# Router ranks and expert totals: PSUM bank placement and the semaphore handshake between tensor and vector engines

A Trainium2 kernel in raw Bass, reviewed for correctness before it was run.

## The reference

~~~python
import jax, jax.numpy as jnp
from jax import lax
import numpy as np
D_MODEL = 1024
BATCH = 1
SEQ = 256
DEPTH = 2
N_EVEN = (DEPTH + 1) // 2
N_ODD = DEPTH // 2
EPS = 1e-6
GRID_W = 64
MEM_LEN = 256
MEM_HEADS = 4
MEM_HEAD_DIM = 64
MEM_WIDTH = MEM_HEADS * MEM_HEAD_DIM
NA_HEADS = 12
NA_HEAD_DIM = 64
NA_WIDTH = NA_HEADS * NA_HEAD_DIM
NA_WIN_ROWS = 8
NA_WIN_COLS = 16
NA_QBLOCK = 16
NA_BAND = 32
GLA_HEADS = 4
GLA_DK = 96
GLA_DV = 192
GLA_KW = GLA_HEADS * GLA_DK
GLA_VW = GLA_HEADS * GLA_DV
GLA_GATE_RANK = 16
GLA_GATE_NORM = 16.0
GLA_CHUNK = 64
D_FF = 2816
N_EXPERTS = 8
TOP_K = 2
D_FF_EXPERT = 3584
MOE_BLOCK = 256
MIX_WIDTH = NA_WIDTH + MEM_WIDTH
EVEN_IN = 3 * NA_WIDTH + MEM_WIDTH
ODD_IN = 2 * GLA_KW + 2 * GLA_VW + 2 * GLA_GATE_RANK + MEM_WIDTH
kernel_name = "hybrid_natten_gla_moe_encoder"
def rms_norm(x, g):
    xf = x.astype(jnp.float32)
    y = xf * lax.rsqrt(jnp.mean(xf * xf, axis=-1, keepdims=True) + EPS)
    return (y * g.astype(jnp.float32)).astype(x.dtype)
def swiglu(x, w_gate, w_up, w_down):
    return (jax.nn.silu(x @ w_gate) * (x @ w_up)) @ w_down
def memory_attention(q, mem_k, mem_v):
    s = jnp.einsum('bthd,bmhd->bhtm', q, mem_k).astype(jnp.float32) * (MEM_HEAD_DIM ** -0.5)
    p = jax.nn.softmax(s, axis=-1).astype(mem_v.dtype)
    o = jnp.einsum('bhtm,bmhd->bthd', p, mem_v)
    return o.reshape(q.shape[0], q.shape[1], MEM_WIDTH)
def neighbourhood_attention(q, k, v, rpb):
    B, T, H, dh = q.shape
    rows = T // GRID_W
    kr = min(NA_WIN_ROWS, rows)
    n_cb = GRID_W // NA_QBLOCK
    qc = np.arange(GRID_W).reshape(n_cb, NA_QBLOCK)
    band0 = np.clip(np.arange(n_cb) * NA_QBLOCK - NA_WIN_COLS // 2, 0, GRID_W - NA_BAND)
    kc = band0[:, None] + np.arange(NA_BAND)[None, :]
    cs = np.clip(qc - NA_WIN_COLS // 2, 0, GRID_W - NA_WIN_COLS)
    col_ok = (kc[:, None, :] >= cs[:, :, None]) & (kc[:, None, :] < cs[:, :, None] + NA_WIN_COLS)
    dc = np.clip(kc[:, None, :] - qc[:, :, None], -(NA_WIN_COLS - 1), NA_WIN_COLS - 1) + NA_WIN_COLS - 1
    col_mask = jnp.asarray(col_ok)
    bias_c = rpb[:, :, dc].astype(jnp.float32)
    kg = k.reshape(B, rows, GRID_W, H, dh)
    vg = v.reshape(B, rows, GRID_W, H, dh)
    qg = jnp.moveaxis(q.reshape(B, rows, n_cb, NA_QBLOCK, H, dh), 1, 0)
    scale = dh ** -0.5
    def row_step(args):
        q_r, r = args
        r0 = jnp.clip(r - kr // 2, 0, rows - kr)
        k_band = lax.dynamic_slice_in_dim(kg, r0, kr, axis=1)[:, :, kc]
        v_band = lax.dynamic_slice_in_dim(vg, r0, kr, axis=1)[:, :, kc]
        dr = r0 + jnp.arange(kr) - r + NA_WIN_ROWS - 1
        bias = jnp.transpose(bias_c[:, dr], (0, 2, 3, 1, 4))
        s = jnp.einsum('bjqhd,bajuhd->bhjqau', q_r, k_band).astype(jnp.float32) * scale + bias[None]
        s = jnp.where(col_mask[None, None, :, :, None, :], s, -jnp.inf)
        shp = s.shape
        p = jax.nn.softmax(s.reshape(shp[0], shp[1], shp[2], shp[3], kr * NA_BAND), axis=-1)
        p = p.reshape(shp).astype(v_band.dtype)
        return jnp.einsum('bhjqau,bajuhd->bjqhd', p, v_band)
    o = lax.map(row_step, (qg, jnp.arange(rows)))
    return jnp.moveaxis(o, 0, 1).reshape(B, T, H * dh)
def gla_direction(q, k, v, g, include_diag):
    C = q.shape[3]
    b = jnp.cumsum(g, axis=3)
    b_last = b[:, :, :, -1:, :]
    q_t = q * jnp.exp(b)
    k_t = k * jnp.exp(-b)
    mask = jnp.asarray(np.tril(np.ones((C, C), dtype=bool), 0 if include_diag else -1))
    a = jnp.where(mask, jnp.einsum('bhncd,bhnsd->bhncs', q_t, k_t), 0.0)
    o_intra = jnp.einsum('bhncs,bhnsv->bhncv', a, v)
    ds = jnp.einsum('bhncd,bhncv->bhndv', k * jnp.exp(b_last - b), v)
    decay = jnp.exp(b_last[:, :, :, 0, :])
    def step(s, inp):
        d_n, ds_n = inp
        return d_n[..., None] * s + ds_n, s
    s0 = jnp.zeros(ds.shape[:2] + ds.shape[3:], jnp.float32)
    _, s_in = lax.scan(step, s0, (jnp.moveaxis(decay, 2, 0), jnp.moveaxis(ds, 2, 0)))
    s_in = jnp.moveaxis(s_in, 0, 2)
    return o_intra + jnp.einsum('bhncd,bhndv->bhncv', q_t, s_in)
def gla_mixer(q, k, v, gk_f, gk_b, gate, g_norm):
    B, T, H, _ = q.shape
    n = T // GLA_CHUNK
    def to_chunks(a):
        return jnp.transpose(a.reshape(B, n, GLA_CHUNK, H, a.shape[-1]), (0, 3, 1, 2, 4)).astype(jnp.float32)
    def from_chunks(a):
        return jnp.transpose(a, (0, 2, 3, 1, 4)).reshape(B, T, H, a.shape[-1])
    def flip(a):
        return a[:, ::-1]
    qs = q * (GLA_DK ** -0.5)
    fwd = gla_direction(to_chunks(qs), to_chunks(k), to_chunks(v), to_chunks(gk_f), True)
    bwd = gla_direction(to_chunks(flip(qs)), to_chunks(flip(k)), to_chunks(flip(v)), to_chunks(flip(gk_b)), False)
    o = from_chunks(fwd) + flip(from_chunks(bwd))
    o = o * lax.rsqrt(jnp.mean(o * o, axis=-1, keepdims=True) + EPS) * g_norm.astype(jnp.float32)
    o = o.reshape(B, T, GLA_VW) * jax.nn.silu(gate.astype(jnp.float32))
    return o.astype(q.dtype)
def moe_swiglu(x, w_router, w_gate, w_up, w_down):
    B, T, D = x.shape
    xf = x.reshape(-1, D)
    n = xf.shape[0]
    logits = (xf @ w_router).astype(jnp.float32)
    top_val, top_idx = lax.top_k(logits, TOP_K)
    weights = jax.nn.softmax(top_val, axis=-1)
    e_flat = top_idx.reshape(-1)
    tok_flat = jnp.repeat(jnp.arange(n), TOP_K)
    w_flat = weights.reshape(-1)
    order = jnp.argsort(e_flat)
    e_s, tok_s, w_s = e_flat[order], tok_flat[order], w_flat[order]
    counts = jnp.bincount(e_flat, length=N_EXPERTS)
    start = jnp.cumsum(counts) - counts
    padded = (counts + MOE_BLOCK - 1) // MOE_BLOCK * MOE_BLOCK
    pend = jnp.cumsum(padded)
    pstart = pend - padded
    dest = pstart[e_s] + jnp.arange(n * TOP_K) - start[e_s]
    cap = n * TOP_K + N_EXPERTS * MOE_BLOCK
    n_blocks = cap // MOE_BLOCK
    x_pad = jnp.zeros((cap, D), x.dtype).at[dest].set(xf[tok_s])
    block_expert = jnp.clip(jnp.searchsorted(pend, jnp.arange(n_blocks) * MOE_BLOCK, side='right'), 0, N_EXPERTS - 1)
    def expert_block(args):
        xb, e = args
        return swiglu(xb, w_gate[e], w_up[e], w_down[e])
    y_pad = lax.map(expert_block, (x_pad.reshape(n_blocks, MOE_BLOCK, D), block_expert)).reshape(cap, D)
    y = y_pad[dest] * w_s[:, None].astype(x.dtype)
    return jax.ops.segment_sum(y, tok_s, num_segments=n).reshape(B, T, D)
def setup_inputs(seed: int = 0) -> dict:
    key = jax.random.key(seed)
    ks = iter(jax.random.split(key, 32))
    D = D_MODEL
    def nrm(shape, scale):
        return scale * jax.random.normal(next(ks), shape, jnp.float32)
    def gain(shape):
        return 1.0 + nrm(shape, 0.02)
    return {
        "x": nrm((BATCH, SEQ, D), 1.0),
        "mem": nrm((BATCH, MEM_LEN, D), 1.0),
        "even_norm1": gain((N_EVEN, D)),
        "even_w_in": nrm((N_EVEN, D, EVEN_IN), D ** -0.5),
        "even_rpb": nrm((N_EVEN, NA_HEADS, 2 * NA_WIN_ROWS - 1, 2 * NA_WIN_COLS - 1), 0.2),
        "even_w_out": nrm((N_EVEN, MIX_WIDTH, D), MIX_WIDTH ** -0.5),
        "even_norm2": gain((N_EVEN, D)),
        "even_w_gate": nrm((N_EVEN, D, D_FF), D ** -0.5),
        "even_w_up": nrm((N_EVEN, D, D_FF), D ** -0.5),
        "even_w_down": nrm((N_EVEN, D_FF, D), D_FF ** -0.5),
        "odd_norm1": gain((N_ODD, D)),
        "odd_w_in": nrm((N_ODD, D, ODD_IN), D ** -0.5),
        "odd_w_gk_fwd": nrm((N_ODD, GLA_GATE_RANK, GLA_KW), GLA_GATE_RANK ** -0.5),
        "odd_b_gk_fwd": nrm((N_ODD, GLA_KW), 0.1),
        "odd_w_gk_bwd": nrm((N_ODD, GLA_GATE_RANK, GLA_KW), GLA_GATE_RANK ** -0.5),
        "odd_b_gk_bwd": nrm((N_ODD, GLA_KW), 0.1),
        "odd_g_norm": gain((N_ODD, GLA_DV)),
        "odd_w_out": nrm((N_ODD, MIX_WIDTH, D), MIX_WIDTH ** -0.5),
        "odd_norm2": gain((N_ODD, D)),
        "odd_w_router": nrm((N_ODD, D, N_EXPERTS), D ** -0.5),
        "odd_w_gate": nrm((N_ODD, N_EXPERTS, D, D_FF_EXPERT), D ** -0.5),
        "odd_w_up": nrm((N_ODD, N_EXPERTS, D, D_FF_EXPERT), D ** -0.5),
        "odd_w_down": nrm((N_ODD, N_EXPERTS, D_FF_EXPERT, D), D_FF_EXPERT ** -0.5),
        "mem_norm": gain((D,)),
        "w_mem_kv": nrm((D, 2 * MEM_WIDTH), D ** -0.5),
        "final_norm": gain((D,)),
    }
def reference(x, mem, even_norm1, even_w_in, even_rpb, even_w_out, even_norm2, even_w_gate, even_w_up,
              even_w_down, odd_norm1, odd_w_in, odd_w_gk_fwd, odd_b_gk_fwd, odd_w_gk_bwd, odd_b_gk_bwd,
              odd_g_norm, odd_w_out, odd_norm2, odd_w_router, odd_w_gate, odd_w_up, odd_w_down,
              mem_norm, w_mem_kv, final_norm):
    B, T, _ = x.shape
    M = mem.shape[1]
    mem_kv = (rms_norm(mem, mem_norm) @ w_mem_kv).reshape(B, M, 2, MEM_HEADS, MEM_HEAD_DIM)
    mem_k, mem_v = mem_kv[:, :, 0], mem_kv[:, :, 1]
    h = x
    for i in range(DEPTH):
        j = i // 2
        if i % 2 == 0:
            u = rms_norm(h, even_norm1[j])
            q, k, v, qm = jnp.split(u @ even_w_in[j], [NA_WIDTH, 2 * NA_WIDTH, 3 * NA_WIDTH], axis=-1)
            mix = neighbourhood_attention(q.reshape(B, T, NA_HEADS, NA_HEAD_DIM),
                                          k.reshape(B, T, NA_HEADS, NA_HEAD_DIM),
                                          v.reshape(B, T, NA_HEADS, NA_HEAD_DIM), even_rpb[j])
            mo = memory_attention(qm.reshape(B, T, MEM_HEADS, MEM_HEAD_DIM), mem_k, mem_v)
            h = h + jnp.concatenate([mix, mo], axis=-1) @ even_w_out[j]
            h = h + swiglu(rms_norm(h, even_norm2[j]), even_w_gate[j], even_w_up[j], even_w_down[j])
        else:
            u = rms_norm(h, odd_norm1[j])
            splits = [GLA_KW, 2 * GLA_KW, 2 * GLA_KW + GLA_VW, 2 * GLA_KW + 2 * GLA_VW,
                      2 * GLA_KW + 2 * GLA_VW + GLA_GATE_RANK, 2 * GLA_KW + 2 * GLA_VW + 2 * GLA_GATE_RANK]
            q, k, v, g, zf, zb, qm = jnp.split(u @ odd_w_in[j], splits, axis=-1)
            gk_f = jax.nn.log_sigmoid((zf @ odd_w_gk_fwd[j] + odd_b_gk_fwd[j]).astype(jnp.float32)) / GLA_GATE_NORM
            gk_b = jax.nn.log_sigmoid((zb @ odd_w_gk_bwd[j] + odd_b_gk_bwd[j]).astype(jnp.float32)) / GLA_GATE_NORM
            mix = gla_mixer(q.reshape(B, T, GLA_HEADS, GLA_DK), k.reshape(B, T, GLA_HEADS, GLA_DK),
                            v.reshape(B, T, GLA_HEADS, GLA_DV),
                            gk_f.reshape(B, T, GLA_HEADS, GLA_DK), gk_b.reshape(B, T, GLA_HEADS, GLA_DK),
                            g, odd_g_norm[j])
            mo = memory_attention(qm.reshape(B, T, MEM_HEADS, MEM_HEAD_DIM), mem_k, mem_v)
            h = h + jnp.concatenate([mix, mo], axis=-1) @ odd_w_out[j]
            h = h + moe_swiglu(rms_norm(h, odd_norm2[j]), odd_w_router[j], odd_w_gate[j], odd_w_up[j], odd_w_down[j])
    return rms_norm(h, final_norm)
_drawn_inputs = setup_inputs
def setup_inputs(seed=0):
    import zlib
    import numpy as np
    out = dict(_drawn_inputs(seed))
    spreads = {}
    factors = {'even_norm1': 2.964,
     'odd_b_gk_fwd': 17.678,
     'mem_norm': 8.0,
     'final_norm': 21.973,
     'even_norm2': 5.982,
     'odd_w_gk_fwd': 7.024,
     'odd_w_gk_bwd': 8.0,
     'odd_b_gk_bwd': 8.0,
     'odd_g_norm': 59.508,
     'odd_norm2': 8.0,
     'odd_norm1': 2.762}
    for name, (base, spread) in spreads.items():
        noise = np.random.default_rng([zlib.crc32(name.encode()), seed]).standard_normal(out[name].shape)
        drawn = base * np.exp(spread * noise) if base else spread * noise
        out[name] = __import__('jax').numpy.asarray(drawn.astype(out[name].dtype))
    for name, factor in factors.items():
        out[name] = (out[name] * factor).astype(out[name].dtype)
    return out
~~~

## The kernel before

This version passed the check below.

Parts that the change does not touch are left out, as marked.

~~~python
from contextlib import ExitStack
import concourse.bass as bass
from concourse import mybir
ALU = mybir.AluOpType
ACT = mybir.ActivationFunctionType
F32 = mybir.dt.float32
F32R = mybir.dt.float32r
I32 = mybir.dt.int32
AX_X = mybir.AxisListType.X
P = 128
D = 1024
T = 256
TT = T // P
KD = D // P
EPS = 1e-6
HEAD = 64
NA_HEADS, MEM_HEADS = 12, 4
GRID_W = 64
ROWS = T // GRID_W
RPB_R, RPB_C = 15, 31
SHIFT_W = 3 * GRID_W - 1
DR0 = 5
NDR = 6
GH, DK, DV = 4, 96, 192
KW, VW = GH * DK, GH * DV
CH = 64
NCH = T // CH
RANK = 16
D_FF = 2816
E = 8
FE = 3584
NEG = -1e30
RAW = 6
CUT = 3
SLOT = 2048
FF_W = 256
FF_N = D_FF // FF_W
FC = 512
NC = FE // FC
UNIT_SLOTS = 6 * NC
HALF = SLOT // 2
RAW_PLACES, ARENA_PLACES = 2 * RAW, 8
PLACES = RAW_PLACES + ARENA_PLACES + 1
MOE_AHEAD = PLACES // 2
MOE_SEMS = 14
assert 2 * UNIT_SLOTS % PLACES == 0 and UNIT_SLOTS % MOE_SEMS == 0 and MOE_SEMS > MOE_AHEAD
MAX_UNITS = E + 3
UCOLS = MAX_UNITS + 1
# ... lines 49 to 51 left out
S_FF = S_OUT0 + N_OUT
S_IN1 = S_FF + N_FF
S_OUT1 = S_IN1 + N_IN1
S_MOE = S_OUT1 + N_OUT
IN1_COLS = [(0, KW), (KW, KW)] + [(2 * KW + 384 * i, 384) for i in range(4)] + [(2 * KW + 2 * VW, 2 * RANK + 256)]
BY_TOKEN = [(t, n) for t in range(TT) for n in range(2)]
BY_HALF = [(t, n) for n in range(2) for t in range(TT)]
BIAS_A, BIAS_B, BIAS_GROUPS = 4, 6, -(-GRID_W // 7)
# ... lines 60 to 82 left out
def shape_constants(np):
    i = np.arange(P)[:, None]
    j = np.arange(P)[None, :]
    same = (i // CH) == (j // CH)
    col = {}
# ... lines 88 to 96 left out
    put("strict_b", (same & (i > j)) * 1.0)
    put("before", (i < j) * 1.0)
    put("ones", np.ones((P, P)))
    put("iota", np.broadcast_to(np.arange(P), (P, P)))
    c = np.arange(P) % GRID_W
    start = np.clip(c - 8, 0, GRID_W - 16)[:, None]
    cc = np.arange(GRID_W)[None, :]
    put("col_mask", np.where((cc >= start) & (cc < start + 16), 0.0, NEG))
    x, dc = np.arange(SHIFT_W)[None, :], np.arange(RPB_C)[:, None]
    shifts = np.zeros((2, 2, 32, SHIFT_W), np.float32)
    shifts[:, 0, :RPB_C] = x + dc == 78
# ... lines 108 to 115 left out
def build(nc, col, tables, shifts, x, mem, gains, rpb, gate_aug, g_norm, router, mem_kv, even_in, even_out,
          even_gate, even_up, even_down, odd_in, odd_out, exp_gate, exp_up, exp_down, out):
    with ExitStack() as ctx:
        def sb(name, shape, dt=F32):
            return ctx.enter_context(nc.sbuf_tensor(name, shape, dt))
        def sem(name):
            return ctx.enter_context(nc.semaphore(name))
        ps = ctx.enter_context(nc.psum_tensor("ps", [P, 8, 512], F32))
# ... lines 124 to 146 left out
        ARENA = 13464
# ... lines 148 to 226 left out
        def by_expert():
            return take(TT * E).rearrange("p (t e) -> p t e", t=TT)
        r_logit, r_cand, r_one1, r_one2, r_rest, r_mask = (by_expert() for _ in range(6))
        r_m1, r_m2, r_idx, r_gap, r_gap_exp, r_w1, r_w2 = (take(TT) for _ in range(7))
        r_over, r_number = take(E), take(E)
        r_sel = take(3 * E).rearrange("p (j e) -> p j e", j=3)
        r_prod = take(3 * E).rearrange("p (j e) -> p j e", j=3)
# ... lines 234 to 273 left out
        dve_own = sem("dve_own")
        logitsT_done, logitsT_copied, logits_done, gap_ready, gap_exp, masks_ready, ranks_done, units_ready = (
            sem("logitsT_done"), sem("logitsT_copied"), sem("logits_done"), sem("gap_ready"), sem("gap_exp"), sem("masks_ready"),
            sem("ranks_done"), sem("units_ready"))
        silu_ready, hid_ready, hid_turned, hT_hi_ready, hT_lo_ready = (
            sem("silu_ready"), sem("hid_ready"), sem("hid_turned"), sem("hT_hi_ready"), sem("hT_lo_ready"))
# ... lines 280 to 287 left out
        def _(sp):
# ... lines 289 to 336 left out
            for c in range(2):
                halves(S_OUT1 + 2 * c, odd_out, 512 * c, 512)
            def expert_loads(base, e, count=UNIT_SLOTS, first_unit=False):
                wg, wu, wd = (w[bass.ds(e, 1)].rearrange("e (k p) f -> p (e k) f", p=P)
                              for w in (exp_gate, exp_up, exp_down))
# ... lines 342 to 348 left out
                for j in range(count):
# ... lines 350 to 357 left out
                    k = src[j].shape[1] // len(pieces)
                    for i, (_, dst) in enumerate(pieces):
                        sp.dma_start(dst.rearrange("p (k n) -> p k n", k=k),
                                     src[j][:, k * i:k * (i + 1), :]).then_inc(moe_land[j % MOE_SEMS], 16)
            expert_loads(0, 0, first_unit=True)
            with sp.Fori(1, E) as u:
                expert_loads(u * UNIT_SLOTS, u)
# ... lines 365 to 377 left out
        def _(act):
# ... lines 379 to 394 left out
            def mean_squares(i, src, pieces):
                for t, n in pieces:
                    cols = slice(512 * n, 512 * (n + 1))
                    act.activation(xn[:, t, cols], src[:, t, cols], ACT.Square, scale=float(D) ** -0.5,
                                   accum_out=ss[:, TT * i + t, n:n + 1]).then_inc(sumsq_ready, 1)
            def turned_high(i):
# ... lines 401 to 437 left out
            for c in range(5):
# ... lines 439 to 445 left out
                for i in range(2):
                    b = 4 * ((c + 1) % 2) + i
                    if c < 3:
                        dst, src = qkT[:, 4 * c + i, :], ps[:, b, 0:T]
                    elif c == 3:
                        dst, src = v0[:, 0, 256 * i:256 * (i + 1)], ps[:, b, 0:256]
                    else:
                        dst, src = v0[:, i, 512:768], ps[:, b, 0:256]
                    act.activation(dst, src, ACT.Copy).then_inc(in0_copied_a, 1)
            attention(0, 16, s_a, pT_a, range(1, 19))
            def norm_after_out(i, slot0, added):
# ... lines 457 to 479 left out
            for i in (0, 2):
                act.activation(qg[0:DK, i, :], ps[0:DK, 4 + i, 0:T], ACT.Copy,
                               scale=float(DK) ** -0.5).then_inc(in1_copied_a, 1)
            products(S_IN1 + 3)
            for i in (0, 2):
# ... lines 485 to 517 left out
            for d in (1, 0):
                for dst, sign in ((qe, 1.0), (ke, -1.0)):
                    act.activation(dst[0:DK, d].rearrange("p (n c) -> p n c", c=CH), cum_ps(d), ACT.Exp,
                                   scale=sign).then_inc(exps_done, 1)
                act.activation(decay[0:DK, d], blast[0:DK, d], ACT.Exp).then_inc(decay_ready, 1)
# ... lines 523 to 635 left out
        def _(dve):
            cut = [0]
            own = [0]
            def mark(ins):
                ins.then_inc(dve_own, 1)
                own[0] += 1
# ... lines 642 to 669 left out
            def attention(first, n, s, pairs0, steps):
                for step in steps:
                    if step < n:
# ... lines 673 to 676 left out
                        for t in range(2):
                            src = ps[:, score_bank(i), T * t:T * (t + 1)]
                            if i < NA_HEADS:
                                x0 = i * NDR + 2 - 2 * t
                                mark(dve.scalar_tensor_tensor(
                                    s[:, i % 3, t, :], src, float(HEAD) ** -0.5,
                                    bias[:, x0:x0 + ROWS, :].rearrange("p x c -> p (x c)"), ALU.mult, ALU.add))
                            else:
                                mark(dve.tensor_scalar(s[:, i % 3, t, :], src, float(HEAD) ** -0.5, None, ALU.mult))
                        settle()
                        dve.tensor_reduce(stat[:, i, :, 0], s[:, i % 3], AX_X, ALU.max,
                                          negate=True).then_inc(scores_max, 1)
                    if 1 <= step <= n:
                        i = first + step - 1
                        dve.wait_ge(probs_exp, 2 * i + 2)
                        mark(dve.reciprocal(stat[:, i, :, 2], stat[:, i, :, 1]))
                        settle()
                        for t in range(2):
                            dve.tensor_scalar(s[:, i % 3, t, :], s[:, i % 3, t, :], stat[:, i, t, 2:3], None,
                                              ALU.mult).then_inc(probs_ready, 1)
                    if step >= 5 and step % 2 == 1:
# ... lines 698 to 744 left out
            for c in range(5):
# ... lines 746 to 752 left out
                for i in (2, 3):
                    b = 4 * ((c + 1) % 2) + i
                    if c < 3:
                        dst, src = qkT[:, 4 * c + i, :], ps[:, b, 0:T]
                    elif c == 3:
                        dst, src = v0[:, 1, 256 * (i - 2):256 * (i - 1)], ps[:, b, 0:256]
                    else:
                        dst, src = qkT[:, 12 + i - 2, :], ps[:, b, 0:T]
                    dve.tensor_copy(dst, src).then_inc(in0_copied_v, 1)
            attention(0, 16, s_a, 0, range(1, 20))
            add_out(S_OUT0, 0, 2)
# ... lines 764 to 786 left out
            for i in (1, 3):
                dve.tensor_scalar(qg[0:DK, i, :], ps[0:DK, 4 + i, 0:T], float(DK) ** -0.5, None,
                                  ALU.mult).then_inc(in1_copied_v, 1)
            products(S_IN1 + 3)
# ... lines 791 to 825 left out
            for d in (1, 0):
                for x, (dst, src) in enumerate(((qe, qg), (ke, kg))):
                    dve.wait_ge(exps_done, 2 * (1 - d) + x + 1)
                    dve.tensor_tensor(dst[0:DK, d], dst[0:DK, d], src[0:DK].rearrange("p h t -> p (h t)"),
                                      ALU.mult).then_inc(qk_ready, 1)
            def o_norm(i):
# ... lines 832 to 840 left out
            for i in range(GH):
# ... lines 842 to 845 left out
                for d in range(2):
                    mark(dve.tensor_copy(st[0:DK, d, 0, :], STATE_PS(d, 0)))
                for k in (1, 2):
                    settle()
                    for d in range(2):
# ... lines 851 to 854 left out
                        if k == 1:
                            mark(ins)
                        else:
                            ins.then_inc(states_ready, 1)
# ... lines 859 to 878 left out
                    o_norm(i - 1)
            for b in range(3):
                if b == 2:
                    o_norm(GH - 1)
                dve.wait_ge(mix_hi, 10 + b + 1)
                dve.tensor_tensor(xt_lo[:, 2 * b:2 * b + 2, :], ps[:, b, :].rearrange("p (k t) -> p k t", k=2),
                                  xt_hi[:, 2 * b:2 * b + 2, :].bitcast(F32), ALU.subtract).then_inc(mix_lo, 1)
            add_out(S_OUT1, 2, 0)
            norm(4, h)
            turned_low(4)
            low_to(S_MOE - 2 + CUT)
            i8 = iota[:, 0:E]
            def over_t(a, n=E):
                return a.unsqueeze(1).broadcast_to([P, TT, n])
            def over_e(a):
                return a.unsqueeze(2).broadcast_to([P, TT, E])
            def first_of_largest(src, m, cand, idx, onehot):
                mark(dve.tensor_reduce(m, src, AX_X, ALU.max))
                settle()
                mark(dve.tensor_tensor(cand, src, over_e(m), ALU.is_equal))
                settle()
                mark(dve.scalar_tensor_tensor(cand, cand, -100.0, over_t(i8), ALU.mult, ALU.add))
                settle()
                mark(dve.tensor_reduce(idx, cand, AX_X, ALU.min))
                settle()
                mark(dve.tensor_tensor(onehot, cand, over_e(idx), ALU.is_equal))
                settle()
            dve.wait_ge(logitsT_done, 1)
            dve.tensor_copy(r_logitT[0:E], ps[0:E, 0, 0:T]).then_inc(logitsT_copied, 1)
            dve.wait_ge(logits_done, 1)
            mark(dve.tensor_copy(r_logit, ps[:, 0, 0:TT * E].rearrange("p (t e) -> p t e", t=TT)))
            settle()
            first_of_largest(r_logit, r_m1, r_cand, r_idx, r_one1)
            mark(dve.scalar_tensor_tensor(r_rest, r_one1, NEG, r_logit, ALU.mult, ALU.add))
            settle()
            first_of_largest(r_rest, r_m2, r_cand, r_idx, r_one2)
            dve.tensor_tensor(r_gap, r_m2, r_m1, ALU.subtract).then_inc(gap_ready, 1)
            dve.tensor_tensor(r_mask, r_one1, r_one2, ALU.add).then_inc(masks_ready, 1)
            mark(dve.memset(u_slot, -1.0))
            mark(dve.memset(u_wt, 0.0))
            dve.wait_ge(gap_exp, 1)
            mark(dve.tensor_scalar(r_w1, r_gap_exp, 1.0, None, ALU.add))
            settle()
            mark(dve.reciprocal(r_w1, r_w1))
            settle()
            mark(dve.tensor_tensor(r_w2, r_gap_exp, r_w1, ALU.mult))
            settle()
            mark(dve.tensor_tensor(r_one1, r_one1, over_e(r_w1), ALU.mult))
            mark(dve.tensor_tensor(r_one2, r_one2, over_e(r_w2), ALU.mult))
            settle()
            mark(dve.tensor_tensor(u_wt[:, :, 0:E], r_one1, r_one2, ALU.add))
            dve.wait_ge(ranks_done, 1)
            dve.wait_ge(masks_ready, 1)
            mark(dve.scalar_tensor_tensor(r_cand, ps[:, 1, 0:TT * E].rearrange("p (t e) -> p t e", t=TT), 1.0,
                                          r_mask, ALU.add, ALU.mult))
            settle()
            mark(dve.tensor_scalar(u_slot[:, :, 0:E], r_cand, -1.0, None, ALU.add))
            def build_picks(v):
                for t in range(TT):
                    dve.tensor_scalar(pick[:, t, :], iota, u_slot[:, t, bass.ds(v, 1)], None,
                                      ALU.is_equal).then_inc(pick_ready, 1)
            def gather_low(v):
                for b in range(2):
                    dve.wait_ge(gx_hi_ready, v * 2 + (b + 1))
                    dve.tensor_tensor(gx_lo[:, 4 * b:4 * b + 4, :],
                                      ps[:, 2 + b, :].rearrange("p (k t) -> p k t", k=4),
                                      gx_hi[:, 4 * b:4 * b + 4, :].bitcast(F32), ALU.subtract
                                      ).then_inc(gx_lo_ready, 1)
            settle()
            build_picks(0)
            mark(dve.tensor_scalar(r_over, ps[:, 1, TT * E:TT * E + E], float(P), None, ALU.is_gt))
            settle()
            mark(dve.tensor_tensor_scan(r_number, const("ones")[:, 0:E], r_over, 0.0, ALU.mult, ALU.add))
            settle()
            for j in range(3):
                mark(dve.scalar_tensor_tensor(r_sel[:, j, :], r_number, float(j + 1), r_over,
                                              ALU.is_equal, ALU.mult))
            settle()
            for dst, vals, off in ([(unit_f[:, 1:4], i8, 0.0)]
                                   + [(u_slot[:, t, E:E + 3], u_slot[:, t, 0:E], -float(P)) for t in range(TT)]
                                   + [(u_wt[:, t, E:E + 3], u_wt[:, t, 0:E], 0.0) for t in range(TT)]):
                mark(dve.tensor_tensor(r_prod, r_sel, vals.unsqueeze(1).broadcast_to([P, 3, E]), ALU.mult))
                settle()
                mark(dve.tensor_reduce(r_sum, r_prod, AX_X, ALU.add))
                settle()
                mark(dve.tensor_scalar(dst, r_sum, off, None, ALU.add))
                settle()
            mark(dve.tensor_copy(unit_f[:, 0:1], r_number[:, E - 1:E]))
            settle()
            dve.tensor_copy(unit_i[:], unit_f).then_inc(units_ready, 1)
            gather_low(0)
            dve.wait_ge(units_ready, 1)
            n_more = dve.value_load(unit_i[0:1, 0:1], min_val=0, max_val=3)
            with dve.Fori(0, n_more + E) as u:
                done = [CUT - 1]
                def low_unit(last):
                    while done[0] <= last:
                        n = S_MOE + done[0]
                        dve.wait_ge(hi_ready, u * UNIT_SLOTS + (n + 1))
                        for at, src in moe_raw(done[0]):
                            cols = slice(at, at + src.shape[1])
                            ins = dve.tensor_tensor(w_lo[:, n % CUT, cols], src,
                                                    w_hi[:, n % CUT, cols].bitcast(F32), ALU.subtract)
                        ins.then_inc(lo_ready, 1)
                        done[0] += 1
                def unit_products(j):
                    low_unit(j + CUT)
                    dve.wait_ge(slot_done, u * UNIT_SLOTS + (S_MOE + j + 1))
                def hT_low(i):
                    dve.wait_ge(hT_hi_ready, u * NC + (i + 1))
                    dve.tensor_tensor(hT_lo[:, i % 2, :], ps[:, 4, :], hT_hi[:, i % 2, :].bitcast(F32),
                                      ALU.subtract).then_inc(hT_lo_ready, 1)
                low_unit(CUT - 1)
                for c in range(NC):
                    if c >= 1:
                        low_unit(moe_slot("gate", c, 1) + CUT)
                        hT_low(c - 1)
                    unit_products(moe_slot("up", c, 1))
                    dve.wait_ge(silu_ready, u * NC + (c + 1))
                    dve.tensor_tensor(hid[:, c % 2, :], silu_sb[:, c % 2, :], ps[:, 2 * (c % 2) + 1, :],
                                      ALU.mult).then_inc(hid_ready, 1)
                    if c == 5:
                        dve.wait_ge(pick_turned, u + 1)
                        build_picks(u + 1)
                low_unit(UNIT_SLOTS - 1)
                hT_low(NC - 1)
                low_unit(moe_slot("down", NC - 2, 1) + CUT)
                gather_low(u + 1)
                for n in range(2):
                    k = slice(4 * n, 4 * n + 4)
                    dve.wait_ge(y_hi_ready, u * 2 + (n + 1))
                    dve.tensor_tensor(y_lo[:, k, :], ps[:, 5 + n, :].rearrange("p (k t) -> p k t", k=4),
                                      y_hi[:, k, :].bitcast(F32), ALU.subtract).then_inc(y_lo_ready, 1)
                for q, (t, n) in enumerate(BY_HALF):
                    hs = h[:, t, 512 * n:512 * (n + 1)]
                    dve.wait_ge(scattered, u * 4 + (q + 1))
                    dve.scalar_tensor_tensor(hs, ps[:, q, :], u_wt[:, t, bass.ds(u, 1)], hs, ALU.mult, ALU.add
                                             ).then_inc(h_added, 1)
                low_unit(UNIT_SLOTS - 2 + CUT)
            norm(5, h)
        @block.tensor
        def _(pe):
            def mul3(dst, a, b, start, stop):
                pe.matmul(dst, a[0], b[0], start=start, stop=False)
                pe.matmul(dst, a[0], b[1], start=False, stop=False)
                return pe.matmul(dst, a[1], b[0], start=False, stop=stop)
            def slot(n, k):
                w = slot_width(n)
                return [a[:, n % CUT, 0:w].rearrange("p (k n) -> p k n", k=k) for a in (w_hi, w_lo)]
            def part(pair, *idx):
                return [a[(slice(None),) + idx] for a in pair]
            xt = (xt_hi, xt_lo)
            hT = (hT_hi, hT_lo)
            def turn(i):
                for t in range(TT):
                    for k in range(KD):
# ... lines 1035 to 1038 left out
                        if t == 1 and k % 2 == 1:
                            ins.then_inc(turned, 1)
            def project(n0, groups, fresh=None, bank_done=None, halves=range(2), before_last=None):
                for half in halves:
                    n = n0 + half
                    w = slot(n, 4)
                    pe.wait_ge(lo_ready, n + 1)
                    if fresh is not None:
                        pe.wait_ge(*fresh[half])
                    for g, (dst, form, tok, cols) in enumerate(groups):
                        if before_last is not None and half == 0 and g == len(groups) - 1:
                            before_last()
                        for k4 in range(4):
# ... lines 1052 to 1054 left out
                            if form == "by token":
                                a, b = b, a
                            ins = mul3(dst, a, b, k == 0, k == KD - 1)
                        if bank_done is not None and half == 1 and g < len(groups) - 1:
                            ins.then_inc(bank_done, 1)
                    ins.then_inc(slot_done, 1)
# ... lines 1061 to 1064 left out
            def attention(first, n, pT, q_of, k_of, v_of, pairs0, steps):
                ahead = 1 if first == 0 else 0
                for step in steps:
                    if step < n:
# ... lines 1069 to 1073 left out
                        for t in range(TT):
                            ins = pe.matmul(ps[:, score_bank(i), T * t:T * (t + 1)], q_of(i)[r, tok[t]], k_of(i)[r, :],
                                            start=True, stop=True)
                        ins.then_inc(scores_done, 1)
                    if 2 + ahead <= step < n + 2 + ahead:
# ... lines 1079 to 1101 left out
            def bias_products(g0, g1):
                for g in range(g0, g1):
                    if g >= 2:
                        pe.wait_ge(bias_ready, g - 1)
                    for cc in range(min(7, GRID_W - 7 * g)):
                        c = 7 * g + cc
                        ins = pe.matmul(ps[:, 6 + g % 2, 72 * cc:72 * cc + 72], shift_r[:, 63 - c:191 - c], rp_cut,
                                        start=True, stop=True)
                    ins.then_inc(bias_mm, 1)
            pe.wait_ge(tables_in, 16)
# ... lines 1112 to 1128 left out
            for c in range(5):
# ... lines 1130 to 1138 left out
                else:
                    gs = [(ps[:, b + t, 0:256], "by token", tok[t], slice(0, 256)) for t in range(TT)]
                    gs += [(ps[:, b + 2 + i, 0:T], "by feature", all_t, slice(256 + P * i, 256 + P * (i + 1)))
                           for i in range(2)]
                project(S_IN0 + 2 * c, gs, fresh=norm_halves(1) if c == 0 else None, halves=range(1) if c == 4 else range(2))
            pe.wait_ge(in0_copied_a, 8)
            pe.wait_ge(in0_copied_v, 8)
# ... lines 1146 to 1149 left out
            attention(*attention0, range(2, 20))
            def project_out(slot0, first_bank, fresh, before_last=None):
                for c in range(2):
                    project(slot0 + 2 * c, [(out_ps(first_bank, c, t), "by token", tok[t], slice(0, 512))
                                            for t in range(TT)], fresh=fresh if c == 0 else None,
                            bank_done=out_bank, before_last=before_last if c == 0 else None)
            project_out(S_OUT0, 2, [(mix_lo, 4), (mix_lo, 8)])
            turn(2)
# ... lines 1158 to 1190 left out
            for part_i, b0 in ((0, 4), (1, 0)):
                project(S_IN1 + 2 * part_i,
                        [(ps[0:DK, b0 + i, 0:T], "by feature", all_t, slice(DK * i, DK * (i + 1)))
                         for i in range(GH)], fresh=norm_halves(3) if part_i == 0 else None)
            for c in range(4):
                b0 = (4 + 2 * c) % 8
# ... lines 1197 to 1208 left out
            for d in range(2):
                for t in range(TT):
                    ins = pe.matmul(ps[0:RANK, 4, T * d + P * t:T * d + P * (t + 1)],
                                    z_sb[:, t, RANK * d:RANK * (d + 1)], ident, start=True, stop=True)
            ins.then_inc(zT_done, 1)
            attention1 = (16, 4, pT_b, lambda i: qm1[:, (i - 16) // 2, :], lambda i: mkT[:, (i - 16) // 2, :],
# ... lines 1215 to 1218 left out
            for i in range(4):
                d, t = i // 2, i % 2
                pe.matmul(ps[:, 4 + i, 0:KW], zT[0:RANK + 1, d, tok[t]], gk_w[0:RANK + 1, KW * d:KW * (d + 1)],
                          start=True, stop=True).then_inc(gate_done, 1)
            attention(*attention1, range(2, 4))
            pe.wait_ge(gate_ready, 4)
            for i in range(4):
# ... lines 1226 to 1231 left out
                for hh in range(2):
                    hd = 2 * (i % 2) + hh
                    for t in range(TT):
                        ins = pe.matmul(ps[0:DK, 6 - 2 * d + i % 2, T * hh + P * t:T * hh + P * (t + 1)],
                                        glog[:, d, t, DK * hd:DK * (hd + 1)], tri, start=True, stop=True)
                ins.then_inc(cum_done, 1)
            for i in range(4):
# ... lines 1239 to 1244 left out
            def state_products(i):
                for d in range(2):
                    for k in range(3):
                        n = k if d == 0 else 3 - k
                        r = slice(CH * (n % 2), CH * (n % 2) + CH)
                        ins = pe.matmul(STATE_PS(d, k), kdt[r, d, n // 2, DK * i:DK * (i + 1)],
                                        v1[r, n // 2, DV * i:DV * (i + 1)], start=True, stop=True)
                ins.then_inc(state_done, 1)
            def chunk_products(i):
                for t in range(TT):
                    for d in range(2):
                        for half in range(2):
                            o = T * i + P * t + CH * half
                            c0 = P * d + CH * t
                            ins = pe.matmul(ps[CH * half:CH * half + CH, 3 + i % 2, c0:c0 + CH],
                                            ke[0:DK, d, o:o + CH], qe[0:DK, d, o:o + CH], start=True, stop=True)
                ins.then_inc(at_done, 1)
            def turn_heads(b):
                pe.wait_ge(o_ready, TT * (b + 2))
                for k in (2 * b, 2 * b + 1):
                    for t in range(TT):
                        o = T * (k % 2) + P * t
                        ins = pe.transpose(ps[:, b, o:o + P], o1[:, t, P * k:P * (k + 1)], ident)
                ins.then_inc(o_turned, 1)
            pe.wait_ge(kdt_ready, 4)
            state_products(0)
            pe.wait_ge(qk_ready, 4)
            chunk_products(0)
            for i in range(GH):
                if i + 1 < GH:
                    if i >= 1:
                        pe.wait_ge(at_ready, 4 * i)
                    chunk_products(i + 1)
                    pe.wait_ge(states_ready, 2 * (i + 1))
                    state_products(i + 1)
                pe.wait_ge(states_ready, 2 * (i + 1))
                pe.wait_ge(at_ready, 4 * (i + 1))
                if i == GH - 1:
                    turn_heads(0)
                if i >= 2:
                    pe.wait_ge(o_ready, TT * (i - 1))
                for t in range(TT):
                    c0 = DV * t
                    pe.matmul(ps[:, 6 + i % 2, c0:c0 + DV], at[:, i % 2, t, :], v1[:, t, DV * i:DV * (i + 1)],
                              start=True, stop=False, skip_group_check=True)
                    for d in range(2):
                        for half in range(2):
                            n = 2 * t + half
                            o = T * i + CH * n
                            k = n - 1 if d == 0 else 2 - n
                            if 0 <= k <= 2:
                                ins = pe.matmul(ps[CH * half:CH * half + CH, 6 + i % 2, c0:c0 + DV],
                                                qe[0:DK, d, o:o + CH], state_bufs[i % 2][0:DK, d, k, :],
                                                start=False, stop=True, skip_group_check=True)
                ins.then_inc(o_done, 1)
            turn_heads(1)
            project_out(S_OUT1, 0, [(mix_lo, 12), (mix_lo, 13)], before_last=lambda: turn_heads(2))
            turn(4)
            pe.wait_ge(rt_cut, 2)
            pe.wait_ge(xt_hi_ready, 20)
            for k in range(KD):
                if k % 2 == 0:
                    pe.wait_ge(xt_lo_ready, 16 + k // 2 + 1)
                ins = mul3(ps[0:E, 0, 0:T], part((rt_hi, rt_lo), k), part(xt, k), k == 0, k == KD - 1)
            ins.then_inc(logitsT_done, 1)
            pe.wait_ge(logitsT_copied, 1)
            for t in range(TT):
                ins = pe.transpose(ps[:, 0, E * t:E * (t + 1)], r_logitT[0:E, tok[t]], ident[0:E, 0:E])
            ins.then_inc(logits_done, 1)
            pe.wait_ge(masks_ready, 1)
            before, ones = const("before"), const("ones")
            pe.matmul(ps[:, 1, 0:E], before, r_mask[:, 0, :], start=True, stop=True)
            for dst, second in ((slice(E, 2 * E), before), (slice(2 * E, 3 * E), ones)):
                pe.matmul(ps[:, 1, dst], ones, r_mask[:, 0, :], start=True, stop=False)
                ins = pe.matmul(ps[:, 1, dst], second, r_mask[:, 1, :], start=False, stop=True)
            ins.then_inc(ranks_done, 1)
            def gather(v):
                pe.wait_ge(pick_ready, v * 2 + 2)
                for b in range(2):
                    for k in range(4 * b, 4 * b + 4):
                        for t in range(TT):
                            ins = pe.matmul(ps[:, 2 + b, P * (k % 4):P * (k % 4 + 1)], xn[:, t, P * k:P * (k + 1)],
                                            pick[:, t, :], start=(t == 0), stop=(t == 1))
                    ins.then_inc(gathered, 1)
            gather(0)
            pe.wait_ge(units_ready, 1)
            n_more = pe.value_load(unit_i[0:1, 0:1], min_val=0, max_val=3)
            gx = (gx_hi, gx_lo)
            with pe.Fori(0, n_more + E) as u:
                def cut_slot(j, k):
                    pe.wait_ge(lo_ready, u * UNIT_SLOTS + (S_MOE + j + 1))
                    return [a[:, (S_MOE + j) % CUT, :].rearrange("p (k n) -> p k n", k=k) for a in (w_hi, w_lo)]
                def hidden(kind, c):
                    for half in range(2):
                        if kind == "gate" and c == 0:
                            pe.wait_ge(gx_lo_ready, u * 2 + (half + 1))
                        w = cut_slot(moe_slot(kind, c, half), 4)
                        for k4 in range(4):
                            k = 4 * half + k4
                            ins = mul3(ps[:, 2 * (c % 2) + (kind == "up"), :], part(gx, k), part(w, k4),
                                       k == 0, k == KD - 1)
                        ins.then_inc(slot_done, 1)
                def turn_hidden(i):
                    pe.wait_ge(hid_ready, u * NC + (i + 1))
                    if i >= 1:
                        pe.wait_ge(hT_lo_ready, u * NC + i)
                    for j in range(4):
                        ins = pe.transpose(ps[:, 4, P * j:P * (j + 1)], hid[:, i % 2, P * j:P * (j + 1)], ident)
                    ins.then_inc(hid_turned, 1)
                def down(i):
                    pe.wait_ge(hT_lo_ready, u * NC + (i + 1))
                    for half in range(2):
                        w = cut_slot(moe_slot("down", i, half), 2)
                        for n in range(2):
                            for k2 in range(2):
                                j = 2 * half + k2
                                ins = mul3(ps[:, 5 + n, :], part(hT, i % 2, slice(P * j, P * (j + 1))),
                                           part(w, k2, slice(512 * n, 512 * (n + 1))),
                                           i == 0 and j == 0, i == NC - 1 and j == 3)
                            if i == NC - 1 and half == 1 and n == 0:
                                ins.then_inc(y_half, 1)
                        ins.then_inc(slot_done, 1)
                for c in range(NC):
                    if c >= 2:
                        pe.wait_ge(silu_ready, u * NC + (c - 1))
                    hidden("gate", c)
                    if c >= 1:
                        turn_hidden(c - 1)
                    if c >= 2:
                        pe.wait_ge(hid_ready, u * NC + (c - 1))
                    hidden("up", c)
                    if c >= 1:
                        down(c - 1)
                    if c == 3:
                        for t in range(TT):
                            ins = pe.transpose(ps[:, 7, P * t:P * (t + 1)], pick[:, t, :], ident)
                        ins.then_inc(pick_turned, 1)
                turn_hidden(NC - 1)
                gather(u + 1)
                down(NC - 1)
                pe.wait_ge(pickT_ready, u + 1)
                for q, (t, n) in enumerate(BY_HALF):
                    pe.wait_ge(y_lo_ready, u * 2 + (n + 1))
                    if q == 2:
                        pe.wait_ge(gx_lo_ready, u * 2 + 4)
                    for y in (y_hi, y_lo):
# ... lines 1391 to 1394 left out
def kernel(**inputs):
# ... lines 1396 to 1400 left out
    arrays = {
# ... lines 1402 to 1408 left out
        "gate_aug": np.concatenate([
            np.concatenate([a["odd_w_gk_fwd"][0], a["odd_w_gk_bwd"][0]], 1),
            np.concatenate([a["odd_b_gk_fwd"][0], a["odd_b_gk_bwd"][0]])[None, :]], 0),
        "g_norm": a["odd_g_norm"],
        "router": a["odd_w_router"][0],
# ... lines 1414 to 1424 left out
    }
    nc = bacc.Bacc("TRN2", target_bir_lowering=False, num_devices=1)
    args = [nc.dram_tensor(n, v.shape, mybir.dt.from_np(v.dtype), kind="ExternalInput").ap()
            for n, v in arrays.items()]
    args.append(nc.dram_tensor("out", (T, D), F32, kind="ExternalOutput").ap())
# ... lines 1430 to 1433 left out
~~~

## The change

The router's rank sums and its per-expert token totals now go to different PSUM banks: ranks stay in bank 1, totals move to bank 0. Each finished sum increments `ranks_done`, so the vector engine can start computing slots and building the first unit's picks as soon as the ranks are complete, while the tensor engine is still summing the totals. The vector engine waits for the second increment just before it compares the totals with 128.

~~~diff
--- before.py
+++ after.py
@@ -945,9 +945,10 @@
                                       gx_hi[:, 4 * b:4 * b + 4, :].bitcast(F32), ALU.subtract
                                       ).then_inc(gx_lo_ready, 1)
             settle()
             build_picks(0)
-            mark(dve.tensor_scalar(r_over, ps[:, 1, TT * E:TT * E + E], float(P), None, ALU.is_gt))
+            dve.wait_ge(ranks_done, 2)
+            mark(dve.tensor_scalar(r_over, ps[:, 0, 0:E], float(P), None, ALU.is_gt))
             settle()
             mark(dve.tensor_tensor_scan(r_number, const("ones")[:, 0:E], r_over, 0.0, ALU.mult, ALU.add))
             settle()
             for j in range(3):
@@ -1313,12 +1314,11 @@
             ins.then_inc(logits_done, 1)
             pe.wait_ge(masks_ready, 1)
             before, ones = const("before"), const("ones")
             pe.matmul(ps[:, 1, 0:E], before, r_mask[:, 0, :], start=True, stop=True)
-            for dst, second in ((slice(E, 2 * E), before), (slice(2 * E, 3 * E), ones)):
-                pe.matmul(ps[:, 1, dst], ones, r_mask[:, 0, :], start=True, stop=False)
-                ins = pe.matmul(ps[:, 1, dst], second, r_mask[:, 1, :], start=False, stop=True)
-            ins.then_inc(ranks_done, 1)
+            for dst, second in ((ps[:, 1, E:2 * E], before), (ps[:, 0, 0:E], ones)):
+                pe.matmul(dst, ones, r_mask[:, 0, :], start=True, stop=False)
+                pe.matmul(dst, second, r_mask[:, 1, :], start=False, stop=True).then_inc(ranks_done, 1)
             def gather(v):
                 pe.wait_ge(pick_ready, v * 2 + 2)
                 for b in range(2):
                     for k in range(4 * b, 4 * b + 4):
~~~

## The check

The check is the build for the chip, then a run in the instruction-level simulator with its race detector on. The run must end, and the outputs must be finite and agree with the reference within bounds. The ways it can end:

A. it passes
B. a data race: two accesses to the same memory (SBUF, PSUM or DRAM) that nothing orders, a PSUM bank conflict among them
C. a semaphore race: a wait that different increments can meet, or an increment or clear that is not ordered with a wait and can change what the wait sees
D. deadlock or hang: instructions wait on each other for ever, whether the build finds the cycle, the simulator stops, or the run times out
E. NaN or inf turns up in an output or on the way
F. wrong values: finite, but they differ from the reference by more than the check allows
G. a read of memory that was never written or still holds another tile's data, or an access out of bounds
H. the build refuses the kernel: no space, an operand or instruction that the hardware rules do not allow, or a check of the builder such as low-precision accumulation
I. the chip stops the program with an error

## The review, before the run

**Bank 0, write after earlier reads.** Bank 0 held first the transposed logits and then the logits. The vector engine reads them through `r_logitT` (increments `logitsT_copied`, on which the PE waits) and through `mark(dve.tensor_copy(r_logit, ps[:, 0, 0:TT * E]...))`. That copy is marked and followed by `settle()`, and the chain down to `r_mask` runs after it. `r_mask` increments `masks_ready`, and `pe.wait_ge(masks_ready, 1)` precedes the rank matmuls. The new write to `ps[:, 0, 0:E]` is therefore ordered after both reads. The last writers of bank 0 are on the PE itself.

**Bank 0, read before reuse.** The next writer is `hidden("gate", 0)` at trip 0, which writes bank `2 * (0 % 2) + 0 = 0`. Before that loop the PE executes `pe.wait_ge(units_ready, 1)`. The `r_over` read is marked and settled, and `units_ready` comes from `unit_i`, at the end of the settled chain. The reuse is safe. `gather(0)` comes between and uses only banks 2 and 3.

**Bank 1.** The ranks are `0:E` and `E:2E`. The first increment sits on the last of the three matmuls that write them, and matmuls finish in program order, so `ranks_done >= 1` covers all 16 columns that `r_cand` reads. The PE does not touch bank 1 again until `hidden("up", 0)`, also behind `units_ready`.

**Overlap of the engines.** After the first increment the PE may be writing the totals while the vector engine reads the ranks. The PSUM page of the Trainium skill says two engines on one bank and quadrant at once collide even at disjoint columns. This was the main suspicion: an early increment with the totals still in bank 1 would have been a conflict. The totals are now in bank 0 and the concurrent read is in bank 1, so the banks differ. The bank 0 read is behind `dve.wait_ge(ranks_done, 2)`.

**Semaphore counts.** The loop has two entries, so there are two increments. Both are from the PE, in order, outside any dynamic loop. The waits are 1 and then 2, on the vector engine. Value 1 can only mean the rank pair, and value 2 only the totals. Several ordered increments from one engine with intermediate waits is the pattern already used by `gate_done` and `gathered`. An unseen waiter on `ranks_done >= 1` in the omitted scalar-engine code would now be released earlier; the visible handshakes give it no reason to exist.

**Deadlock.** Between the first and second increment the PE waits for nothing. `gather(0)` waits for `pick_ready` 2, which `build_picks(0)` supplies before the new vector wait. Neither side waits on the other in a circle.

**Accumulation flags.** Each pair opens with `start=True` and closes with `stop=True`. The totals' start clears the written-bits of bank 0, where no group is open. The rank groups in bank 1 are closed and unaffected. The second matmul adds onto the columns the first one wrote.

**Values and shapes.** The totals are `ones·mask0 + ones·mask1` as before, an `[P, E]` result on all 128 partitions. The reader's slice moves from `TT * E : TT * E + E` in bank 1 to `0:E` in bank 0, matching the writer. All eight columns are written before the read, so no stale logits remain there. Operand dtypes are unchanged, and the vector instruction takes a single PSUM input.

**Other paths.** Removing the trailing `ins.then_inc` drops no signal, because both remaining calls carry their own. `gather` assigns its own `ins`. The picks of `build_picks(0)` depend only on `u_slot` columns `0:E`, which are settled before it.

The place that deserves least trust is the reuse of bank 0 between the logits copy and the first gate product. Both ends are closed, by `masks_ready` and `units_ready`.

Chances: A 94%, B 2%, C 1%, D 0.5%, E 0.5%, F 1%, G 0.5%, H 0.5%, I 0%.

Forecast: A

## The result

The version passed the check.

## Which parts matter

Each of these was run through the same check:

- the change without its part at lines 949 to 949 (from `mark(dve.tensor_scalar(r_over, ps[:, 1, TT * E:TT * E + E], float(P), `) of the kernel before: passed the check
- the change without its part at lines 1317 to 1320 (from `for dst, second in ((slice(E, 2 * E), before), (slice(2 * E, 3 * E), o`) of the kernel before: deadlocked ("DeadlockException: Deadlock detected! / simulate(): machine quiescent with 21 timeline(s) still parked — deadlock: /   core 0 I-1959: parked on SemWait { wait: SyncWait { sync_type: semaphore, id: 206, ant_name: Some("units_ready"), wait_mode: sem_ge_imm, wait_value: Some(1), wait_reg: None }, receive_overhead_ns: 4 }")

## Why

**Two increments, two waits.** The new loop has two entries, and each ends in `pe.matmul(dst, second, r_mask[:, 1, :], start=False, stop=True).then_inc(ranks_done, 1)`. Both increments come from the tensor engine, in program order and outside any dynamic loop. Value 1 therefore means the ranks are complete and value 2 means the totals are. The vector engine waits for 1 before `r_cand`, and for 2 by `dve.wait_ge(ranks_done, 2)` before `r_over`.

The run without the change at lines 1317 to 1320 tests this count. There the old code gives one increment in all, so the vector engine's wait for 2 can never be met. That wait stands before `dve.tensor_copy(unit_i[:], unit_f).then_inc(units_ready, 1)` in the vector program, so `units_ready` stays at 0. The tensor engine passes `gather(0)`, fed by the earlier `build_picks(0)`, and reaches `pe.wait_ge(units_ready, 1)`. The message shows an instruction parked on `units_ready` at value 1. It does not say which engine that is.

**Ranks and totals in different banks.** After the first increment the tensor engine may still write the totals while the vector engine reads the ranks from `ps[:, 1, 0:TT * E]`. The totals go to `ps[:, 0, 0:E]`, so the two accesses are in banks 1 and 0. Had the early increment been added with the totals left in bank 1, a write and a read could have met in one bank, even at disjoint columns. That variant was not run.

**Bank 0 is free when the totals arrive.** Its last reader is the copy into `r_logit`. That copy is marked and settled, and `r_mask` is derived from it. The increment of `masks_ready` on `r_mask` is met by `pe.wait_ge(masks_ready, 1)` before the rank matmuls.

**Bank 0 stays untouched until `r_over` has read it.** `gather(0)` may run at the same time as that read, because `build_picks(0)` comes before it, but it writes `ps[:, 2 + b, ...]`, banks 2 and 3. The next writer of bank 0 is `hidden("gate", 0)`, behind `units_ready`, which follows the settled `r_over` chain. With the totals in bank 2 or 3, `gather(0)` could have overwritten or collided with them (not run).

**Accumulation.** The totals' `start=True` clears written-bits in bank 0, where no group is open. The second matmul then adds onto the columns the first wrote. The counts are sums of zeros and ones up to 256.

**What the other partial run shows.** Without the change at line 949 the vector engine reads `ps[:, 1, TT * E:TT * E + E]`, columns that the new rank code no longer writes. That run still passed, so the check's result did not depend on reading the new totals.

The code suggests why. An expert wrongly flagged gets `u_slot` minus 128. With at most 128 tokens its slots then lie between -129 and -1, no entry of `iota` matches, and the extra unit picks nothing. As long as no more than three experts are flagged, wrong flags can lose data only where some expert holds more than 128 tokens.

Whether the old bytes compared false or up to three harmless extra units ran is not settled. Nor do the runs show that any expert in the drawn inputs exceeds 128 tokens. So the totals' correctness rests on reading the code, since the check appears not to exercise it. A wait for 1 instead of 2 at that line could race with the totals' matmuls in bank 0 (not run).

## On a chip

The simulator pass does not show real timing between the engines; on a chip the PSUM page of the Trainium skill says a same-bank, same-quadrant access by two engines is not arbitrated but raises an error and can return wrong data. Here the two banks and the increments attached to the matmuls themselves guard against that, which rests on the code and that page. No chip run is shown.

## The review in hindsight

The forecast was right, and the deciding step was "The totals are now in bank 0 and the concurrent read is in bank 1, so the banks differ", together with the count of two increments against the waits for 1 and 2. The run with the tensor-engine part left out confirmed the count: with one increment the wait for 2 never ends.

One real gap: under values the review checked the slices, the columns written, the dtypes and the single PSUM input. It did not ask whether the check would notice wrong totals. The code from `r_over` through the `-float(P)` offset shows that a falsely flagged expert picks no tokens, so, with at most three experts flagged, errors of that kind are invisible unless an expert holds more than 128 tokens. The run without the change at line 949 passed while reading columns that were no longer written for this purpose, which fits this but does not show whether any expert was falsely flagged.

## What to carry to other kernels

When one completion signal is split into several, recount the increments against every wait on it, and check that whatever is still being written after the early signal lies in another PSUM bank than what is read then. Follow the moved data's new bank both ways: the last access of each engine before it, and every other access, reads included, up to its own read. A part that can be left out with the check still passing is not thereby proved idle; the inputs may not reach the case it serves, so judge it from the code.
